# A change to a kernel

A Trainium2 kernel in Tile for eight cores. Each change is traced through the code before it is run; then its result is given, and at the end why.

## The inputs

From the reference program:

~~~python
D_MODEL = 1024
BATCH = 1
SEQ = 512
DEPTH = 1
HEAD_DIM = 64
BLK = 128
RMS_EPS = 1e-6
NSA_HEADS = 8
NSA_KV_GROUPS = 2
NSA_CMP_LEN = 32
NSA_CMP_STRIDE = 16
NSA_CMP_HIDDEN = 256
NSA_SLC_LEN = 64
NSA_N_SEL = 16
NSA_WINDOW = 512
DIL_CONFIGS = ((128, 1), (512, 4), (2048, 16))
DIL_HEADS_PER_GROUP = 4
DIL_HEADS = DIL_HEADS_PER_GROUP * len(DIL_CONFIGS)
D_FF = ((8 * D_MODEL // 3 + 127) // 128) * 128
Q_NSA = NSA_HEADS * HEAD_DIM
KV_NSA = NSA_KV_GROUPS * HEAD_DIM
GATE_NSA = NSA_HEADS * 3
QKV_DIL = DIL_HEADS * HEAD_DIM
IN_DIM = Q_NSA + 6 * KV_NSA + GATE_NSA + 3 * QKV_DIL + 2 * D_MODEL
DIL_OUT = DIL_HEADS_PER_GROUP * HEAD_DIM
kernel_name = "hybrid_nsa_dilated_macaron_block"
_drawn_inputs = setup_float32
def setup_float32(seed: int = 0) -> dict:
    key = jax.random.key(0)
    ks = iter(jax.random.split(key, 32))
    def w(shape, fan_in):
        return jax.random.normal(next(ks), (DEPTH,) + shape, jnp.float32) * fan_in ** -0.5
    def gain():
        return 1.0 + 0.01 * jax.random.normal(next(ks), (DEPTH, D_MODEL), jnp.float32)
    inp = {}
    inp["x"] = jax.random.normal(next(ks), (BATCH, SEQ, D_MODEL), jnp.float32)
    inp["ffn1_pre"] = gain()
    inp["ffn1_post"] = gain()
    inp["ffn1_w_gate"] = w((D_MODEL, D_FF), D_MODEL)
    inp["ffn1_w_up"] = w((D_MODEL, D_FF), D_MODEL)
    inp["ffn1_w_down"] = w((D_FF, D_MODEL), D_FF)
    inp["mix_pre"] = gain()
    inp["mix_post"] = gain()
    inp["w_in"] = w((D_MODEL, IN_DIM), D_MODEL)
    inp["nsa_pe_k"] = 0.1 * jax.random.normal(next(ks), (DEPTH, NSA_CMP_LEN, HEAD_DIM), jnp.float32)
    inp["nsa_w_ck1"] = w((NSA_CMP_LEN * HEAD_DIM, NSA_CMP_HIDDEN), NSA_CMP_LEN * HEAD_DIM)
    inp["nsa_w_ck2"] = w((NSA_CMP_HIDDEN, HEAD_DIM), NSA_CMP_HIDDEN)
    inp["nsa_pe_v"] = 0.1 * jax.random.normal(next(ks), (DEPTH, NSA_CMP_LEN, HEAD_DIM), jnp.float32)
    inp["nsa_w_cv1"] = w((NSA_CMP_LEN * HEAD_DIM, NSA_CMP_HIDDEN), NSA_CMP_LEN * HEAD_DIM)
    inp["nsa_w_cv2"] = w((NSA_CMP_HIDDEN, HEAD_DIM), NSA_CMP_HIDDEN)
    inp["w_nsa_o"] = w((Q_NSA, D_MODEL), Q_NSA)
    inp["w_dil_o"] = w((DIL_OUT, D_MODEL), DIL_OUT)
    inp["w_mix_out"] = w((D_MODEL, D_MODEL), D_MODEL)
    inp["ffn2_pre"] = gain()
    inp["ffn2_post"] = gain()
    inp["ffn2_w_gate"] = w((D_MODEL, D_FF), D_MODEL)
    inp["ffn2_w_up"] = w((D_MODEL, D_FF), D_MODEL)
    inp["ffn2_w_down"] = w((D_FF, D_MODEL), D_FF)
    return inp
def setup_float32(seed=0):
    import zlib
    import numpy as np
    out = dict(_drawn_inputs(seed))
    spreads = {}
    factors = {'ffn1_pre': 6.258,
     'ffn1_post': 8.0,
     'mix_pre': 5.249,
     'mix_post': 47.695,
     'nsa_pe_k': 8.0,
     'ffn2_pre': 64.0,
     'ffn2_post': 64.0,
     'nsa_pe_v': 8.0}
    for name, (base, spread) in spreads.items():
        noise = np.random.default_rng([zlib.crc32(name.encode()), seed]).standard_normal(out[name].shape)
        drawn = base * np.exp(spread * noise) if base else spread * noise
        out[name] = __import__('jax').numpy.asarray(drawn.astype(out[name].dtype))
    for name, factor in factors.items():
        out[name] = (out[name] * factor).astype(out[name].dtype)
    return out
def setup_inputs():
    return {k: jnp.asarray(v).astype(jnp.bfloat16) for k, v in setup_float32(0).items()}
~~~

## The kernel

This version passes the check below.

~~~python
import numpy as np
import ml_dtypes
import concourse.bass as bass
from concourse import mybir
AF = mybir.ActivationFunctionType
ALU = mybir.AluOpType
AX = mybir.AxisListType
BF = mybir.dt.bfloat16
F32 = mybir.dt.float32
F16 = mybir.dt.float16
I32 = mybir.dt.int32
HS = 2.0 ** -6
G8 = [list(range(8))]
NEG = -1.0e30
EPS = 1e-6
RC = (1.87659903, -1.25210246, 0.37550364)
CORES = ("core_a", "core_b", "hbm")
QN, KS, KW, KD0, QD, KD1, KD2, QKW = 0, 256, 512, 768, 1024, 1408, 1536, 1664
def input_shard_spec():
    return {
        "ffn1_w_gate": (None, None, CORES),
        "ffn1_w_up": (None, None, CORES),
        "ffn1_w_down": (None, CORES, None),
        "ffn2_w_gate": (None, None, CORES),
        "ffn2_w_up": (None, None, CORES),
        "ffn2_w_down": (None, CORES, None),
        "w_nsa_o": (None, None, CORES),
        "w_dil_o": (None, None, CORES),
    }
def _tok():
    p = np.arange(256)
    R, j = p // 32, p % 32
    return 4 * (32 * (R % 2) + j) + R // 2
def _consts():
    bf = ml_dtypes.bfloat16
    t = _tok()
    c0 = np.zeros((128, 128 + 1024 + 128), np.float32)
    c0[:, :128] = np.eye(128)
    for qb in range(2):
        tq = t[qb * 128:(qb + 1) * 128]
        m = np.where(t[None, :] <= tq[:, None], 0.0, NEG)
        for br in range(2):
            c0[:, 128 + (qb * 2 + br) * 256: 128 + (qb * 2 + br + 1) * 256] = m
        for half in range(2):
            ce = 16 * np.arange(32) + 31
            mc = np.where((ce[None, :] <= (tq + 256 * half)[:, None]) & (np.arange(32) < 31)[None, :], 0.0, NEG)
            o = 128 + 1024 + (half * 2 + qb) * 32
            c0[:, o:o + 32] = mc
    c1 = np.zeros((2, 128, 1536), np.float32)
    for b in range(2):
        tq = t[b * 128:(b + 1) * 128]
        d = tq[:, None] - t[None, :]
        c1[b, :, 0:256] = np.where((d >= 0) & (d <= 128), 0.0, NEG)
        do = tq[:, None] - tq[None, :]
        g1 = np.where((do >= 0) & (do % 4 == 0), 0.0, NEG)
        g2 = np.where((do >= 0) & (do % 16 == 0), 0.0, NEG)
        c1[b, :, 256:384] = g1
        c1[b, :, 384:512] = g2
        dA = d + 256
        c1[b, :, 512:768] = np.where((dA >= 0) & (dA <= 128), 0.0, NEG)
        c1[b, :, 768:1024] = c1[b, :, 0:256]
        c1[b, :, 1024:1152] = np.where(do % 4 == 0, 0.0, NEG)
        c1[b, :, 1152:1280] = g1
        c1[b, :, 1280:1408] = np.where(do % 16 == 0, 0.0, NEG)
        c1[b, :, 1408:1536] = g2
    c2 = np.zeros((8, 2, 4, QKW), np.float32)
    c3 = np.zeros((1, 32), np.float32)
    c3[0] = 16.0 * np.arange(32) - 240.0
    sl12 = (2.0 ** (-8.0 * np.arange(1, 13) / 12)).astype(np.float32)
    rnd = lambda a: np.asarray(a, np.float32).astype(np.float16).astype(np.float32)
    for r in range(8):
        j, b = r // 2, r % 2
        for h in range(2):
            kp = (t + 256 * h - 256).astype(np.float32)
            own = kp[b * 128:(b + 1) * 128]
            c2[r, h, 0, QN:QN + 256] = 2.0 ** -(r + 1)
            c2[r, h, 0, KS:KS + 256] = kp
            c2[r, h, 0, KW:KW + 256] = kp
            for o, k in ((KD0, kp), (KD1, own), (KD2, own)):
                n = len(k)
                c2[r, h, 0, o:o + n] = k
                c2[r, h, 1, o:o + n] = k
                c2[r, h, 2, o:o + n] = 1.0
                c2[r, h, 3, o:o + n] = 1.0
            for g in range(3):
                s = sl12[4 * g + j]
                shi = rnd(s)
                slo = rnd(s - shi)
                u = -s * own
                uhi = rnd(u)
                o = QD + g * 128
                c2[r, h, 0, o:o + 128] = shi
                c2[r, h, 1, o:o + 128] = slo
                c2[r, h, 2, o:o + 128] = uhi
                c2[r, h, 3, o:o + 128] = rnd(u - uhi)
    return c0.astype(bf), c1.astype(bf), c2.astype(np.float16), c3.astype(np.float16)
def kernel(tc, ins, outs):
    nc = tc.nc
    PE, DVE, ACT, POOL, SP = nc.tensor, nc.vector, nc.scalar, nc.gpsimd, nc.sync
    out = outs[0]
    pid = nc.partition_id()
    c0, c1, c2, c3 = _consts()
    dc0 = nc.inline_tensor(c0, name="cst0")
    dc1 = nc.inline_tensor(c1, name="cst1")
    dc2 = nc.inline_tensor(c2, name="cst2")
    dc3 = nc.inline_tensor(c3, name="cst3")
    from contextlib import ExitStack
    with ExitStack() as es:
        wp = es.enter_context(tc.sbuf_pool(name="w", bufs=1))
        sp = es.enter_context(tc.sbuf_pool(name="s", bufs=1))
        rp = es.enter_context(tc.sbuf_pool(name="r", bufs=2))
        pp = es.enter_context(tc.psum_pool(name="ps", bufs=1))
        def ps(tag, shape, dt=F32, bufs=2):
            return pp.tile(shape, dt, name="p_" + tag, tag=tag, bufs=bufs)
        xs = sp.tile([64, 1024], BF, name="xs")
        xv = ins["x"][0].rearrange("(h i j c) d -> c i h j d", h=2, i=2, j=32, c=4)
        for h in range(2):
            (SP, ACT)[h].dma_start(out=xs[32 * h:32 * h + 32, :],
                         in_=xv[bass.ds(pid // 2, 1), bass.ds(pid % 2, 1), h].rearrange("a b j d -> (a b j) d"))
        ident = wp.tile([128, 128], BF, name="ident")
        ACT.dma_start(out=ident[:], in_=dc0[:, 0:128])
        ident = ident[:]
        id16 = wp.tile([128, 128], F16, name="id16")
        DVE.tensor_copy(id16[:], ident)
        gl = wp.tile([128, 128], BF, name="gl")
        gn = ["ffn1_pre", "ffn1_post", "mix_pre", "mix_post", "ffn2_pre", "ffn2_post"]
        DVE.memset(gl[:], 0.0)
        gl0 = wp.tile([8, 128], BF, name="gl0")
        ACT.dma_start(out=gl0[:], in_=ins[gn[0]][0].rearrange("(a b) -> a b", b=128))
        def load_gl(ev):
            for i, n in enumerate(gn):
                load(gl[8 * i:8 * i + 8, :], ins[n][0].rearrange("(a b) -> a b", b=128), ev)
            load(gl[48:64, :], ins["nsa_pe_k"][0].rearrange("(a l) d -> a (l d)", l=2), ev)
            load(gl[64:80, :], ins["nsa_pe_v"][0].rearrange("(a l) d -> a (l d)", l=2), ev)
        def load(out, in_, ev=None):
            d = SP.dma_start(out=out, in_=in_)
            if ev is not None:
                tc.add_manual_dep(d.ins, ev.ins.name,
                                  mybir.DependencyInfo(mybir.DependencyClass.Sync, mybir.DependencyReason.DATA), reason="load order")
        def ffn_tiles(pre):
            return (wp.tile([128, 8, 352], BF, name=pre + "g", tag="fwg"), wp.tile([128, 8, 352], BF, name=pre + "u", tag="fwu"),
                    wp.tile([128, 3, 1024], BF, name=pre + "d", tag="fwd"))
        def load_gu(pre, W, ev=None):
            load(W[0][:], ins[pre + "_w_gate"][0].rearrange("(k p) c -> p k c", p=128), ev)
            load(W[1][:], ins[pre + "_w_up"][0].rearrange("(k p) c -> p k c", p=128), ev)
        def load_d(pre, W, ev=None):
            load(W[2][:, 0:2, :], ins[pre + "_w_down"][0, 0:256].rearrange("(k p) c -> p k c", p=128), ev)
            load(W[2][0:96, 2, :], ins[pre + "_w_down"][0, 256:352], ev)
        w1 = ffn_tiles("ffn1")
        load_gu("ffn1", w1)
        win = ins["w_in"][0].rearrange("(k p) c -> p k c", p=128)
        def kvo(s):
            return 512 + 128 * s + 64 * (pid // 4)
        def dlo(s, g):
            return 1304 + 768 * s + 256 * g + 64 * (pid // 2)
        WTc = [(pid * 64, kvo(2)), (kvo(4), dlo(1, 0)), (kvo(0), kvo(1)),
               (dlo(0, 0), dlo(0, 1)), (dlo(0, 2), dlo(1, 1)), (dlo(1, 2),)]
        WT = [wp.tile([128, 8, 64 * len(c)], BF, name=f"wt{i}") for i, c in enumerate(WTc)]
        def load_wt(i, ev):
            for u, o in enumerate(WTc[i]):
                load(WT[i][:, :, 64 * u:64 * u + 64], win[:, :, bass.ds(o, 64)], ev)
        WV = wp.tile([128, 8, 323], BF, name="wv")
        def load_wv(ev):
            for d, o, n in ((0, kvo(3), 64), (64, kvo(5), 64), (128, dlo(2, 0), 64), (192, 1280 + 3 * pid, 3),
                            (195, dlo(2, 1), 64), (259, dlo(2, 2), 64)):
                load(WV[:, :, d:d + n], win[:, :, bass.ds(o, n)], ev)
        wck, wcv = wp.tile([128, 16, 256], BF, name="wck"), wp.tile([128, 16, 256], BF, name="wcv")
        wc2 = wp.tile([128, 2, 2, 64], BF, name="wc2")
        def load_wc(kv, ev):
            load((wck, wcv)[kv][:], ins[("nsa_w_ck1", "nsa_w_cv1")[kv]][0].rearrange("(k p) c -> p k c", p=128), ev)
            load(wc2[:, kv], ins[("nsa_w_ck2", "nsa_w_cv2")[kv]][0].rearrange("(k p) c -> p k c", p=128), ev)
        QK = [sp.tile([68, QKW], F16, name=f"qk{h}") for h in range(2)]
        kc = sp.tile([65, 32], F16, name="kc")
        DVE.memset(kc[0:64, :], 0.0)
        cst = wp.tile([128, 1280], BF, name="cst")
        dm = wp.tile([128, 1536], BF, name="dm")
        def load_masks(ev):
            for h in range(2):
                load(QK[h][64:68, :], dc2[bass.ds(pid, 1), h].rearrange("a r c -> (a r) c"), ev)
            load(kc[64:65, :], dc3[:, :], ev)
            load(cst[:, 128:1280], dc0[:, 128:1280], ev)
            load(dm[:], dc1[bass.ds(pid % 2, 1)].rearrange("a p c -> (a p) c"), ev)
        WM = wp.tile([128, 8, 2, 128], BF, name="wm")
        wno = wp.tile([128, 8, 128], BF, name="wno")
        wmx = wp.tile([128, 8, 1024], BF, name="wmx")
        def load_wm(ev):
            for u in range(2):
                load(WM[:, :, u, :], win[:, :, bass.ds(3608 + 1024 * u + pid * 128, 128)], ev)
            load(wno[0:64], ins["w_nsa_o"][0].rearrange("(h d) c -> d h c", d=64), ev)
            load(wno[64:128, 0:4], ins["w_dil_o"][0].rearrange("(h d) c -> d h c", d=64), ev)
        def load_wmx(ev):
            for u in range(4):
                load(wmx[:, 2 * u:2 * u + 2], ins["w_mix_out"][0, 256 * u:256 * u + 256].rearrange("(k p) c -> p k c", p=128), ev)
        ones = wp.tile([128, 128], BF, name="ones")
        DVE.memset(ones[:], 1.0)
        epsr = wp.tile([1, 2, 2, 32], BF, name="epsr")
        for i, sc in enumerate((1.0, HS * HS)):
            v = 1024 * EPS * sc
            hi = float(np.float32(v).astype(ml_dtypes.bfloat16))
            DVE.memset(epsr[:, i, 0, :], hi)
            DVE.memset(epsr[:, i, 1, :], v - hi)
        gT = wp.tile([128, 48], F32, name="gT")
        g0T = wp.tile([128, 8], F32, name="g0T")
        T2 = []
        for i in range(2):
            t = sp.tile([128, 32 + 512 + 4], F16, name=f"t2{i}")
            POOL.memset(t[:, 0:32], 0.0)
            POOL.memset(t[64:128, 540:548], 0.0)
            T2.append(t)
        def gains0():
            p = ps("t", [128, 8], BF)
            PE.transpose(p[:], gl0[:], ident[0:8, 0:8])
            DVE.tensor_copy(g0T[:], p[:])
        def gains():
            glt = ps("t", [128, 128], BF)
            PE.transpose(glt[:], gl[:], ident)
            DVE.tensor_scalar(out=gT[:], in0=glt[:, 0:48], scalar1=32.0 * RC[2], scalar2=None, op0=ALU.mult)
            for i in (1, 5):
                DVE.tensor_scalar(out=gT[:, 8 * i:8 * i + 8], in0=gT[:, 8 * i:8 * i + 8], scalar1=0.5, scalar2=None, op0=ALU.mult)
            for i in range(2):
                DVE.tensor_copy(T2[i][:, 0:32:2], glt[:, 48 + 16 * i:64 + 16 * i])
        gk = sp.tile([128, 2, 2, 32], BF, name="gk")
        POOL.memset(gk[:], 0.0)
        xT = [sp.tile([128, 8, 32], F32, name=f"xT{h}") for h in range(2)]
        def first_norm():
            sq = rp.tile([64, 1024], BF, name="xsq", tag="xsq", bufs=1)
            ss = rp.tile([64, 1], F32, name="xss")
            ACT.activation(sq[:], xs[:], AF.Square, accum_out=ss[:])
            DVE.tensor_scalar(out=ss[:], in0=ss[:], scalar1=1.0 / 1024, scalar2=EPS, op0=ALU.mult, op1=ALU.add)
            r = rsq(ss[:], 1, "x")
            xn = sp.tile([64, 1024], F16, name="xn")
            DVE.tensor_scalar(out=xn[:], in0=xs[:], scalar1=r[:], scalar2=RC[2], op0=ALU.mult, op1=ALU.mult)
            tp = ps("t", [128, 8, 64], F16)
            for d in range(8):
                PE.transpose(tp[:, d, :], xn[:, 128 * d:128 * d + 128], id16[0:64, 0:64])
            hs = []
            for h in range(2):
                hh = sp.tile([128, 8, 32], F16, name=f"ha{h}")
                DVE.tensor_tensor(out=hh[:], in0=tp[:, :, 32 * h:32 * h + 32], in1=bc_t(g0T[:]), op=ALU.mult)
                hs.append(hh)
            return hs
        def load_state():
            xp = ps("t", [128, 8, 64], BF)
            for d in range(8):
                PE.transpose(xp[:, d, :], xs[:, 128 * d:128 * d + 128], ident[0:64, 0:64])
            for h in range(2):
                DVE.tensor_copy(xT[h][:], xp[:, :, 32 * h:32 * h + 32])
        def bc_t(ap):
            return ap.unsqueeze(2).to_broadcast([128, 8, 32])
        def rsq(ss, n, nm):
            p = ss.shape[0]
            y, a, b = (rp.tile([p, n], F32, name=k + nm, tag=k) for k in ("ny", "na", "nb"))
            DVE.tensor_scalar(out=y[:].bitcast(I32), in0=ss.bitcast(I32), scalar1=-0.5, scalar2=float(0x5f3759df), op0=ALU.mult, op1=ALU.add)
            DVE.tensor_tensor(out=a[:], in0=y[:], in1=y[:], op=ALU.mult)
            DVE.tensor_tensor(out=b[:], in0=a[:], in1=ss, op=ALU.mult)
            DVE.scalar_tensor_tensor(out=a[:], in0=b[:], scalar=RC[1] / RC[2], in1=b[:], op0=ALU.add, op1=ALU.mult)
            DVE.scalar_tensor_tensor(out=y[:], in0=a[:], scalar=RC[0] / RC[2], in1=y[:], op0=ALU.add, op1=ALU.mult)
            return y
        def rstd(src, nm, kind=0):
            sq = rp.tile([128, 8, 32], BF, name="sq" + nm, tag="sq")
            ACT.activation(sq[:], src, AF.Square)
            yield
            ss = ps("r", [128, 32])
            for i in range(2):
                PE.matmul(ss[:], ones[0:1, :], epsr[:, kind, i, :], start=(i == 0), stop=False)
            for d in range(8):
                PE.matmul(ss[:], ones[:], sq[:, d, :], start=False, stop=(d == 7))
            return rsq(ss[:], 32, nm)
        def gmul(src, gi, nm):
            t = rp.tile([128, 8, 32], F32, name="gm" + nm, tag="gm")
            DVE.tensor_tensor(out=t[:], in0=src, in1=bc_t(gT[:, 8 * gi:8 * gi + 8]), op=ALU.mult)
            return t
        def bc_d(r):
            return r[:].unsqueeze(1).to_broadcast([128, 8, 32])
        def pre_norm(h, gi, nm, dt):
            r = yield from rstd(xT[h][:], nm)
            g = gmul(xT[h][:], gi, nm)
            hh = sp.tile([128, 8, 32], dt, name="h" + nm)
            DVE.tensor_tensor(out=hh[:], in0=g[:], in1=bc_d(r), op=ALU.mult)
            return hh
        def post_norm(h, f, gi, nm, kind=0):
            r = yield from rstd(f, nm, kind)
            g = gmul(f, gi, nm)
            y = rp.tile([128, 8, 32], F32, name="y" + nm, tag="yy", bufs=1)
            DVE.tensor_tensor(out=y[:], in0=g[:], in1=bc_d(r), op=ALU.mult)
            DVE.tensor_tensor(out=xT[h][:], in0=xT[h][:], in1=y[:], op=ALU.add)
        junk = wp.tile([128, 512], BF, name="junk")
        DVE.memset(junk[:], 1.0)
        def warm(n, cols=512):
            p = ps("mm", [128, 512])
            for _ in range(n):
                PE.matmul(p[:, 0:cols], ones[:], junk[:, 0:cols], start=True, stop=True)
        class Co:
            def __init__(self, g):
                self.g, self.v, self.done = g, None, False
            def step(self, n=1):
                for _ in range(n):
                    if not self.done:
                        try:
                            next(self.g)
                        except StopIteration as e:
                            self.v, self.done = e.value, True
                return self
            def end(self):
                while not self.done:
                    self.step()
                return self.v
        def coll(out_ap, in_ap, stream, **kw):
            with tc.collective(replica_groups=G8, shared_outs=[out_ap], sems=1, stream=stream) as cc:
                (s,) = cc.sems
                inc = cc.remote_dma_broadcast_einops(out_ap, in_ap, remote_sem=s, **kw)
                cc.wait_inc(s, inc, acquire=[out_ap])
        def gather_h(hh, h, nm, dt):
            if nm[0] == "b":
                o = sp.tile([128, 8, 256], dt, name="hg" + nm)
                coll(o[:].rearrange("p k (r t) -> p k r t", t=32), hh[:], f"s{h}", repeat="R p k t -> S p k R t")
                return o
            o = sp.tile([128, 8, 8, 32], dt, name="hg" + nm, tag=f"hga{h}")
            coll(o[:].rearrange("p r k t -> p r (k t)"), hh[:].rearrange("p k t -> p (k t)"), f"s{h}", repeat="R p f -> S p R f")
            return o
        def ffn(hg, W, h, nm, dt, hook=None):
            wg, wu, wd = W
            hid = sp.tile([128, 3, 256], dt, name="hid" + nm, tag=f"hid{h}")
            for ct in range(3):
                m = 128 if ct < 2 else 96
                gu = ps("mm" if ct < 2 else "s", [128, 2, 256])
                for k in range(8):
                    mm = PE.matmul(gu[0:m, 0, :], wg[:, k, 128 * ct:128 * ct + m], hg[:, :, k, :], start=(k == 0), stop=(k == 7))
                    if hook and ct == 0 and k == 0:
                        hook(mm)
                yield
                for k in range(8):
                    PE.matmul(gu[0:m, 1, :], wu[:, k, 128 * ct:128 * ct + m], hg[:, :, k, :], start=(k == 0), stop=(k == 7))
                sg = rp.tile([128, 256], F32, name="sg" + nm, tag="sg")
                ACT.activation(sg[0:m], gu[0:m, 0, :], AF.Silu)
                DVE.scalar_tensor_tensor(out=hid[0:m, ct, :], in0=gu[0:m, 1, :], scalar=HS if dt is F16 else 1.0, in1=sg[0:m], op0=ALU.mult, op1=ALU.mult)
                yield
            snd = sp.tile([128, 8, 8, 32], dt, name="sd" + nm, tag=f"sd{h}")
            def down(o, dp, cts):
                for e in range(2):
                    d = 2 * dp + e
                    for ct in cts:
                        m = 128 if ct < 2 else 96
                        PE.matmul(o[:, e, :], wd[0:m, ct, 128 * d:128 * d + 128], hid[0:m, ct, :], start=(ct == 0), stop=(ct == 2))
            def send(o, dp):
                ov = snd[:, :, 2 * dp:2 * dp + 2, :].rearrange("p s d t -> p d s t")
                iv = o[:].rearrange("p d (s t) -> p d s t", t=32)
                ACT.activation(ov, iv, AF.Copy)
            oo = [ps("mm", [128, 2, 256]) for _ in range(2)]
            for ct in range(2):
                for dp in range(2):
                    for e in range(2):
                        d = 2 * dp + e
                        PE.matmul(oo[dp][:, e, :], wd[:, ct, 128 * d:128 * d + 128], hid[:, ct, :], start=(ct == 0 and e == 0), stop=False)
            yield
            for dp in range(2):
                for e in range(2):
                    d = 2 * dp + e
                    PE.matmul(oo[dp][:, e, :], wd[0:96, 2, 128 * d:128 * d + 128], hid[0:96, 2, :], start=False, stop=(e == 1))
                send(oo[dp], dp)
            yield
            for dp in range(2, 4):
                o = ps("s", [128, 2, 256])
                down(o, dp, range(3))
                send(o, dp)
                yield
            rcv = sp.tile([128, 8, 256], dt, name="rc" + nm, tag=f"rc{h}")
            coll(rcv[:], snd[:].rearrange("p s d t -> p s (d t)"), f"s{h}", rearrange="R p S f -> S p R f")
            return rcv
        def reduce(rcv, which, hook=None):
            f = ps("r", [128, 8, 32])
            for r in range(8):
                mm = PE.matmul(f[:].rearrange("p d t -> p (d t)"), id16[:] if which < 2 else ident, rcv[:, r, :], start=(r == 0), stop=(r == 7))
                if hook and r == 0:
                    hook(mm)
            return f
        Vt, Vo, TG, MG = [None] * 2, [None] * 2, [None] * 2, [None] * 2
        def proj(hg, h, hook=None):
            ho = sp.tile([128, 8, 128], F16, name=f"ho{h}")
            DVE.tensor_copy(ho[:], hg[:, :, bass.ds((pid % 2) * 128, 128)])
            q = QK[h]
            def evac(i, dst, src, scale=None, off=0):
                if i % 2 == 0:
                    ACT.activation(dst, src, AF.Copy, scale=1.0 if scale is None else scale)
                elif scale is not None:
                    DVE.tensor_scalar(out=dst, in0=src, scalar1=scale, scalar2=None, op0=ALU.mult)
                else:
                    DVE.tensor_copy(dst, src)
            for i in range(2, -1, -1):
                p = ps("mm", [128, 256])
                for k in range(8):
                    mm = PE.matmul(p[:], WT[i][:, k, :], hg[:, k, :], start=(k == 0), stop=(k == 7))
                    if hook and i == 2 and k == 0:
                        hook(mm)
                yield
                if i == 0:
                    evac(0, q[0:64, QN:QN + 256], p[0:64], 0.125)
                    evac(1, q[0:64, KS:KS + 256], p[64:128])
                elif i == 1:
                    evac(0, q[0:64, KW:KW + 256], p[0:64])
                    evac(1, q[0:64, KD0:KD0 + 256], p[64:128])
                else:
                    for kv in range(2):
                        src = p[64 * kv:64 * kv + 64].rearrange("p (c i) -> p c i", c=4)
                        b0 = 32 + 256 * h
                        d0 = T2[kv][0:64, b0:b0 + 256].rearrange("p (i c) -> p c i", c=4)
                        evac(kv, d0, src)
                        d1 = T2[kv][64:128, b0 - 1:b0 + 255].rearrange("p (i c) -> p c i", c=4)
                        evac(kv + 1, d1, src)
            Vt[h] = sp.tile([128, 2, 192], BF, name=f"v{h}")
            TG[h] = sp.tile([128, 2, 3], F32, name=f"tg{h}")
            for blk in range(2):
                p = ps("mm", [128, 195])
                for k in range(8):
                    PE.matmul(p[:], hg[:, k, 128 * blk:128 * blk + 128], WV[:, k, 0:195], start=(k == 0), stop=(k == 7))
                yield
                evac(blk, Vt[h][:, blk, :], p[:, 0:192])
                ACT.activation(TG[h][:, blk, 0:2], p[:, 193:195], AF.Tanh, scale=0.5)
                ACT.activation(TG[h][:, blk, 2:3], p[:, 192:193], AF.Tanh, scale=0.5)
            Vo[h] = sp.tile([128, 128], BF, name=f"vo{h}")
            p = ps("mm", [128, 3, 128])
            for i in range(3):
                m = 128 if i < 2 else 64
                for k in range(8):
                    PE.matmul(p[0:m, i, :], WT[3 + i][:, k, :], ho[:, k, :], start=(k == 0), stop=(k == 7))
            yield
            evac(0, q[0:64, QD:QD + 128], p[0:64, 0], 0.125)
            evac(1, q[0:64, QD + 128:QD + 256], p[64:128, 0], 0.125)
            evac(0, q[0:64, QD + 256:QD + 384], p[0:64, 1], 0.125)
            evac(1, q[0:64, KD1:KD1 + 128], p[64:128, 1])
            evac(0, q[0:64, KD2:KD2 + 128], p[0:64, 2])
            p = ps("mm", [128, 128])
            for k in range(8):
                PE.matmul(p[:], ho[:, k, :], WV[:, k, 195:323], start=(k == 0), stop=(k == 7))
            evac(1, Vo[h][:], p[:])
            yield
        def merge_gates(hg, h):
            MG[h] = sp.tile([128, 2, 256], F32, name=f"mg{h}")
            p = ps("mm", [128, 2, 256])
            for u in range(2):
                for k in range(8):
                    PE.matmul(p[:, u, :], WM[:, k, u, :], hg[:, k, :], start=(k == 0), stop=(k == 7))
                yield
            ACT.activation(MG[h][:], p[:], AF.Tanh, scale=0.5)
        vc = [None] * 2
        pe_sb = sp.tile([128, 2, 2], F32, name="pe_sb")
        def compress(h):
            n = 17 if h == 0 else 16
            st = 0 if h == 0 else 17 * 16
            hp = ps("mm", [128, 2, 2, n])
            for kv, w in enumerate((wck, wcv)):
                for hh in range(2):
                    for lp in range(16):
                        PE.matmul(hp[:, kv, hh, :], w[:, lp, 128 * hh:128 * hh + 128],
                                  T2[kv][:, st + 2 * lp: st + 2 * lp + 16 * (n - 1) + 1:16], start=(lp == 0), stop=(lp == 15))
            if h == 0:
                DVE.tensor_copy(pe_sb[:], hp[:, :, :, 0])
                src, nb, c_0 = hp[:, :, :, 2:17], 15, 0
            else:
                src, nb, c_0 = hp[:], 16, 15
            u = rp.tile([128, 2, 2, nb], F32, name="cu", tag=f"cu{h}")
            DVE.tensor_tensor(out=u[:], in0=src, in1=pe_sb[:].unsqueeze(3).to_broadcast([128, 2, 2, nb]), op=ALU.add)
            a = rp.tile([128, 2, 2, nb], F32, name="ca", tag=f"ca{h}")
            DVE.scalar_tensor_tensor(out=a[:], in0=u[:], scalar=0.044715, in1=u[:], op0=ALU.mult, op1=ALU.mult)
            DVE.scalar_tensor_tensor(out=a[:], in0=a[:], scalar=1.0, in1=u[:], op0=ALU.add, op1=ALU.mult)
            th = rp.tile([128, 2, 2, nb], F32, name="cth", tag=f"cth{h}")
            ACT.activation(th[:], a[:], AF.Tanh, scale=0.7978845608028654)
            DVE.scalar_tensor_tensor(out=gk[:, :, :, c_0:c_0 + nb], in0=th[:], scalar=1.0, in1=u[:], op0=ALU.add, op1=ALU.mult)
            yield
            kp = ps("mm", [64, 64 + 64])
            nv = 16 if h == 0 else 32
            for hh in range(2):
                PE.matmul(kp[0:64, 0:nb], wc2[:, 0, hh, :], gk[:, 0, hh, c_0:c_0 + nb], start=(hh == 0), stop=(hh == 1))
            for hh in range(2):
                PE.matmul(kp[0:nv, 64:128], gk[:, 1, hh, 0:nv], wc2[:, 1, hh, :], start=(hh == 0), stop=(hh == 1))
            DVE.tensor_scalar(out=kc[0:64, c_0:c_0 + nb], in0=kp[0:64, 0:nb], scalar1=0.5, scalar2=None, op0=ALU.mult)
            vc[h] = sp.tile([nv, 64], BF, name=f"vc{h}")
            DVE.tensor_scalar(out=vc[h][:], in0=kp[0:nv, 64:128], scalar1=0.5, scalar2=None, op0=ALU.mult)
            yield
        osb = [sp.tile([128, 256], BF, name=f"osb{h}") for h in range(2)]
        for h in range(2):
            POOL.memset(osb[h][64:128, 128:256], 0.0)
        def attn_nsa(h):
            q = QK[h]
            nk = 256 * (h + 1)
            ncb = 16 if h == 0 else 32
            nblk = 2 * (h + 1)
            PTs = sp.tile([128, 2 * nblk, 256], BF, name=f"pt{h}")
            PTc = sp.tile([ncb, 256], BF, name=f"ptc{h}")
            nm = rp.tile([128, 2, 3], F32, name="nm", tag="nm")
            den = rp.tile([128, 2, 3], F32, name="den", tag="den")
            sc = rp.tile([128, 2, 3], F32, name="sc", tag="sc")
            P = [rp.tile([128, 2, 512], BF, name="P", tag="P") for _ in range(2)]
            Pc = [rp.tile([128, 32], BF, name="Pc", tag="Pc") for _ in range(2)]
            qsl = [slice(QN + 128 * qb, QN + 128 * qb + 128) for qb in range(2)]
            def mx(out, in_):
                DVE.tensor_reduce(out=out, in_=in_, axis=AX.X, op=ALU.max, negate=True)
            def weights(b, c):
                DVE.tensor_scalar(out=den[:, b, c], in0=den[:, b, c], scalar1=1e-30, scalar2=None, op0=ALU.max)
                DVE.reciprocal(sc[:, b, c], den[:, b, c])
                DVE.scalar_tensor_tensor(out=sc[:, b, c], in0=TG[h][:, b, c], scalar=1.0, in1=sc[:, b, c], op0=ALU.add, op1=ALU.mult)
            def scale_p(qb):
                weights(slice(qb, qb + 1), slice(0, 2))
                for br in range(2):
                    DVE.tensor_scalar(out=P[qb][:, br, 0:nk], in0=P[qb][:, br, 0:nk], scalar1=sc[:, qb, br:br + 1], scalar2=0.25, op0=ALU.mult, op1=ALU.mult)
            for qb in range(2):
                qs = qsl[qb]
                if h == 0:
                    S = ps("s", [128, 2, 256])
                    PE.matmul(S[:].rearrange("p a b -> p (a b)"), ident, cst[:, 128 + qb * 512:128 + qb * 512 + 512], start=True, stop=False)
                    PE.matmul(S[:, 0], q[0:65, qs], q[0:65, KS:KS + 256], start=False, stop=False)
                    PE.matmul(S[:, 1], q[0:65, qs], q[0:65, KW:KW + 256], start=False, stop=True)
                    mx(nm[:, qb, 0:2], S[:])
                    for br in range(2):
                        ACT.activation(P[qb][:, br, 0:nk], S[:, br], AF.Exp, bias=nm[:, qb, br:br + 1], accum_out=den[:, qb, br:br + 1])
                    scale_p(qb)
                    yield
                else:
                    for br in range(2):
                        S = ps("s", [128, 512])
                        ko = KS if br == 0 else KW
                        PE.matmul(S[:, 0:256], q[0:65, qs], QK[0][0:65, ko:ko + 256], start=True, stop=True)
                        PE.matmul(S[:, 256:512], ident, cst[:, 128 + (2 * qb + br) * 256:128 + (2 * qb + br + 1) * 256], start=True, stop=False)
                        PE.matmul(S[:, 256:512], q[0:65, qs], q[0:65, ko:ko + 256], start=False, stop=True)
                        mx(nm[:, qb, br:br + 1], S[:])
                        ACT.activation(P[qb][:, br, 0:nk], S[:], AF.Exp, bias=nm[:, qb, br:br + 1], accum_out=den[:, qb, br:br + 1])
                        if br == 1:
                            scale_p(qb)
                        yield
            Sc = ps("r", [128, 2, ncb])
            for qb in range(2):
                mo = 128 + 1024 + (2 * h + qb) * 32
                PE.matmul(Sc[:, qb], ident, cst[:, mo:mo + ncb], start=True, stop=False)
                PE.matmul(Sc[:, qb], q[0:65, qsl[qb]], kc[0:65, 0:ncb], start=False, stop=True)
            mx(nm[:, :, 2], Sc[:])
            DVE.tensor_scalar(out=nm[:, :, 2], in0=nm[:, :, 2], scalar1=1.0e20, scalar2=None, op0=ALU.min)
            for qb in range(2):
                ACT.activation(Pc[qb][:, 0:ncb], Sc[:, qb], AF.Exp, bias=nm[:, qb, 2:3], accum_out=den[:, qb, 2:3])
            weights(slice(0, 2), 2)
            for qb in range(2):
                DVE.tensor_scalar(out=Pc[qb][:, 0:ncb], in0=Pc[qb][:, 0:ncb], scalar1=sc[:, qb, 2:3], scalar2=0.25, op0=ALU.mult, op1=ALU.mult)
            yield
            for br in range(2):
                for k2 in range(h + 1):
                    ptp = ps("t", [128, 2, 256], BF)
                    for qb in range(2):
                        for kk in range(2):
                            kb = 2 * k2 + kk
                            PE.transpose(ptp[:, kk, 128 * qb:128 * qb + 128], P[qb][:, br, 128 * kb:128 * kb + 128], ident)
                    i = br * nblk + 2 * k2
                    (DVE.tensor_copy if (br + k2) % 2 == 0 else ACT.copy)(PTs[:, i:i + 2, :], ptp[:])
                    yield
            ptcp = ps("t", [ncb, 256], BF)
            for qb in range(2):
                PE.transpose(ptcp[:, 128 * qb:128 * qb + 128], Pc[qb][:, 0:ncb], ident)
            DVE.tensor_copy(PTc[:], ptcp[:])
            yield
            o = ps("r", [64, 256])
            for i in range(2 * nblk):
                br, kb = i // nblk, i % nblk
                PE.matmul(o[:], Vt[kb // 2][:, kb % 2, 64 * br:64 * br + 64], PTs[:, i, :], start=(i == 0), stop=False)
            PE.matmul(o[:], vc[h][:], PTc[:], start=False, stop=True)
            ACT.copy(osb[h][0:64, :], o[:])
            yield
        def attn_dil(h):
            q = QK[h]
            n = 512 * (h + 1)
            nm = rp.tile([128, 2], F32, name="dnm", tag="dnm")
            den = rp.tile([128, 2], F32, name="dden", tag="dden")
            P = sp.tile([128, n], BF, name=f"dP{h}")
            Q = lambda g: q[0:68, QD + 128 * g:QD + 128 * g + 128]
            Ss = []
            if h == 0:
                S = ps("s", [128, 512])
                PE.matmul(S[:], ident, dm[:, 0:512], start=True, stop=False)
                PE.matmul(S[:, 0:256], Q(0), q[0:68, KD0:KD0 + 256], start=False, stop=False)
                PE.matmul(S[:, 256:384], Q(1), q[0:68, KD1:KD1 + 128], start=False, stop=False)
                PE.matmul(S[:, 384:512], Q(2), q[0:68, KD2:KD2 + 128], start=False, stop=True)
                Ss.append(S)
            else:
                q0 = QK[0]
                for u in range(2):
                    S = ps("s", [128, 512])
                    PE.matmul(S[:], ident, dm[:, 512 + 512 * u:1024 + 512 * u], start=True, stop=False)
                    if u == 0:
                        PE.matmul(S[:, 0:256], Q(0), q0[0:68, KD0:KD0 + 256], start=False, stop=False)
                        PE.matmul(S[:, 256:512], Q(0), q[0:68, KD0:KD0 + 256], start=False, stop=True)
                    else:
                        PE.matmul(S[:, 0:128], Q(1), q0[0:68, KD1:KD1 + 128], start=False, stop=False)
                        PE.matmul(S[:, 128:256], Q(1), q[0:68, KD1:KD1 + 128], start=False, stop=False)
                        PE.matmul(S[:, 256:384], Q(2), q0[0:68, KD2:KD2 + 128], start=False, stop=False)
                        PE.matmul(S[:, 384:512], Q(2), q[0:68, KD2:KD2 + 128], start=False, stop=True)
                    Ss.append(S)
            for u in range(h + 1):
                DVE.tensor_reduce(out=nm[:, u:u + 1], in_=Ss[u][:], axis=AX.X, op=ALU.max, negate=True)
            if h == 1:
                DVE.tensor_tensor(out=nm[:, 0:1], in0=nm[:, 0:1], in1=nm[:, 1:2], op=ALU.min)
            for u in range(h + 1):
                ACT.activation(P[:, 512 * u:512 * u + 512], Ss[u][:], AF.Exp, bias=nm[:, 0:1], accum_out=den[:, u:u + 1])
            if h == 1:
                DVE.tensor_tensor(out=den[:, 0:1], in0=den[:, 0:1], in1=den[:, 1:2], op=ALU.add)
            DVE.tensor_scalar(out=den[:, 0:1], in0=den[:, 0:1], scalar1=1e-30, scalar2=None, op0=ALU.max)
            DVE.reciprocal(den[:, 1:2], den[:, 0:1])
            DVE.tensor_scalar(out=P[:], in0=P[:], scalar1=den[:, 1:2], scalar2=0.5, op0=ALU.mult, op1=ALU.mult)
            nb = 4 * (h + 1)
            PT = sp.tile([128, nb, 128], BF, name=f"dpt{h}")
            yield
            for u in range(h + 1):
                ptp = ps("t", [128, 4, 128], BF)
                for i in range(4):
                    PE.transpose(ptp[:, i, :], P[:, 512 * u + 128 * i:512 * u + 128 * i + 128], ident)
                (DVE.tensor_copy if u == 0 else ACT.copy)(PT[:, 4 * u:4 * u + 4, :], ptp[:])
                yield
            if h == 0:
                vs = [Vt[0][:, 0, 128:192], Vt[0][:, 1, 128:192], Vo[0][:, 0:64], Vo[0][:, 64:128]]
            else:
                vs = [Vt[0][:, 0, 128:192], Vt[0][:, 1, 128:192], Vt[1][:, 0, 128:192], Vt[1][:, 1, 128:192],
                      Vo[0][:, 0:64], Vo[1][:, 0:64], Vo[0][:, 64:128], Vo[1][:, 64:128]]
            o = ps("r", [64, 128])
            for i in range(nb):
                PE.matmul(o[:], vs[i], PT[:, i, :], start=(i == 0), stop=(i == nb - 1))
            DVE.tensor_copy(osb[h][64:128, 0:128], o[:])
            yield
        def gather_o(h):
            og = sp.tile([128, 8, 256], BF, name=f"og{h}")
            coll(og[:], osb[h][:], f"s{h}", repeat="R p f -> S p R f")
            return og
        def out_proj(og, h, hook):
            yn = ps("mm", [128, 256])
            yd = ps("mm", [128, 256])
            for r in range(8):
                mm = PE.matmul(yn[:], wno[0:64, r, :], og[0:64, r, :], start=(r == 0), stop=(r == 7))
            for b in range(2):
                for j in range(4):
                    PE.matmul(yd[:, 128 * b:128 * b + 128], wno[64:128, j, :], og[64:128, 2 * j + b, 0:128], start=(j == 0), stop=(j == 3))
            y = sp.tile([128, 8, 32], BF, name=f"ysb{h}")
            with tc.high_priority():
                a = rp.tile([128, 256], F32, name="ya", tag="ya", bufs=1)
                bb = rp.tile([128, 256], F32, name="yb", tag="yb", bufs=1)
                DVE.scalar_tensor_tensor(out=a[:], in0=MG[h][:, 0, :], scalar=1.0, in1=yn[:], op0=ALU.add, op1=ALU.mult)
                DVE.scalar_tensor_tensor(out=bb[:], in0=MG[h][:, 1, :], scalar=1.0, in1=yd[:], op0=ALU.add, op1=ALU.mult)
                DVE.tensor_tensor(out=y[:].rearrange("p a b -> p (a b)"), in0=a[:], in1=bb[:], op=ALU.add)
            yr = sp.tile([128, 8, 32], BF, name=f"yr{h}")
            coll(yr[:], y[:], f"s{h}", rearrange="R p S f -> S p R f")
            yield
            f = ps("r", [128, 8, 32])
            for d in range(8):
                for r in range(8):
                    mm = PE.matmul(f[:, d, :], wmx[:, r, 128 * d:128 * d + 128], yr[:, r, :], start=(r == 0), stop=(r == 7))
                    if hook and d + r == 0:
                        hook(mm)
            return f
        def final(h):
            xb = sp.tile([128, 8, 32], BF, name=f"xb{h}")
            DVE.tensor_copy(xb[:], xT[h][:])
            tp = ps("t", [32, 1024], BF)
            for d in range(8):
                PE.transpose(tp[:, 128 * d:128 * d + 128], xb[:, d, :], ident)
            xo = sp.tile([32, 1024], BF, name=f"xo{h}")
            ACT.copy(xo[:], tp[:])
            xg = (wp.tile([32, 8, 1024], BF, name="xg0", tag="wmx") if h == 0 else sp.tile([32, 8, 1024], BF, name="xg1"))
            coll(xg[:], xo[:], f"s{h}", repeat="R p f -> S p R f")
            ov = out[0].rearrange("(h i j c) d -> h j c i d", h=2, i=2, j=32, c=4)[h]
            for c in range(4):
                SP.dma_start(out=ov[:, c], in_=xg[:, 2 * c:2 * c + 2, :])
        order = es.enter_context(tc.manual_schedule(engines={mybir.EngineType.PE, mybir.EngineType.SP}))
        warm(14)
        gains0()
        H0 = [gather_h(hh, h, f"a{h}", F16) for h, hh in enumerate(first_norm())]
        load_state()
        load_d("ffn1", w1)
        load_wt(2, None)
        def g1(ev):
            load_gl(ev)
            for i in (1, 0, 3, 4, 5):
                load_wt(i, ev)
        def g2(ev):
            load_wv(ev)
            load_masks(ev)
        def g3(ev):
            load_wc(0, ev)
            load_wc(1, ev)
        def g4(ev):
            load_wm(ev)
            load_wmx(ev)
        def g5(ev):
            load_gu("ffn2", w2, ev)
            load_d("ffn2", w2, ev)
        w2 = ffn_tiles("ffn2")
        def mid(h, which, f, gi, nm, dt, hook=None, kind=0):
            with tc.high_priority():
                if which is not None:
                    f = reduce(f, which, hook)
            for g in (post_norm(h, f[:], gi, "p" + nm, kind), pre_norm(h, gi + 1, nm, dt)):
                while True:
                    try:
                        with tc.high_priority():
                            next(g)
                    except StopIteration as e:
                        hh = e.value
                        break
                    yield
            return gather_h(hh, h, nm, dt)
        rA = Co(ffn(H0[0], w1, 0, "a0", F16, g1)).end()
        fB = Co(ffn(H0[1], w1, 1, "a1", F16)).step(1)
        gains()
        fB.step(2)
        mA = Co(mid(0, 0, rA, 1, "b0", F16, g2, 1)).step(1)
        fB.step(1)
        mA.step(1)
        fB.step(3)
        hA = mA.end()
        rB = fB.end()
        pA = Co(proj(hA, 0, g3)).step(2)
        mB = Co(mid(1, 1, rB, 1, "b1", F16, None, 1)).step(1)
        pA.step(2)
        mB.step(1)
        pA.step(3)
        hB = mB.end()
        pA.end()
        cA, nA, dA = Co(compress(0)), Co(attn_nsa(0)), Co(attn_dil(0))
        cA.step(1)
        nA.step(2)
        dA.step(1)
        cA.end()
        nA.step(1)
        pB = Co(proj(hB, 1, g4)).step(1)
        nA.step(2)
        dA.step(1)
        pB.step(1)
        nA.end()
        dA.end()
        ogA = gather_o(0)
        pB.end()
        cB, nB, dB = Co(compress(1)), Co(attn_nsa(1)), Co(attn_dil(1))
        cB.step(1)
        nB.step(2)
        gA, gB = Co(merge_gates(hA, 0)), Co(merge_gates(hB, 1))
        gA.end()
        cB.end()
        nB.step(2)
        oA = Co(out_proj(ogA, 0, g5)).step(1)
        dB.step(1)
        nB.step(1)
        gB.step(1)
        nB.step(2)
        fA = oA.end()
        nB.step(2)
        mA = Co(mid(0, None, fA, 3, "c0", BF)).step(1)
        dB.step(2)
        nB.step(1)
        mA.step(1)
        dB.end()
        nB.end()
        ogB = gather_o(1)
        h2A = mA.end()
        gB.end()
        oB = Co(out_proj(ogB, 1, None)).step(1)
        fA = Co(ffn(h2A, w2, 0, "c0", BF)).step(1)
        fB = oB.end()
        mB = Co(mid(1, None, fB, 3, "c1", BF)).step(1)
        fA.step(2)
        mB.step(1)
        fA.step(3)
        h2B = mB.end()
        rA = fA.end()
        fB = Co(ffn(h2B, w2, 1, "c1", BF)).step(2)
        def last(h, r):
            yield from post_norm(h, reduce(r, 2 + h)[:], 5, f"pc{h}")
            yield
            final(h)
        lA = Co(last(0, rA)).step(1)
        fB.step(1)
        lA.step(1)
        fB.step(3)
        lA.end()
        rB = fB.end()
        Co(last(1, rB)).end()
~~~

## The check

Each version is built for the chip and then run in the instruction-level simulator with its race detector on. The run must end, and the outputs must be finite and agree with the reference within bounds. A version can fail by a data race, a semaphore race, a deadlock, NaN or inf, wrong values, a read of memory that it has not written, or a refusal by the build. The simulator fills memory that was never written with NaN and refuses most reads of bytes that still belong to an earlier tile. Tile gives a tile its slot at its first write; tiles of one tag take their slots in the order in which the code first writes them, while other ready work may be reordered; a deadlock over slots is found when the kernel is built.

## Change 1, to the kernel above

~~~diff
--- before.py
+++ after.py
@@ -186,6 +186,7 @@
         def load_wm(ev):
             for u in range(2):
                 load(WM[:, :, u, :], win[:, :, bass.ds(3608 + 1024 * u + pid * 128, 128)], ev)
+        def load_wno(ev):
             load(wno[0:64], ins["w_nsa_o"][0].rearrange("(h d) c -> d h c", d=64), ev)
             load(wno[64:128, 0:4], ins["w_dil_o"][0].rearrange("(h d) c -> d h c", d=64), ev)
         def load_wmx(ev):
@@ -276,8 +277,11 @@
             r = yield from rstd(xT[h][:], nm)
             g = gmul(xT[h][:], gi, nm)
             hh = sp.tile([128, 8, 32], dt, name="h" + nm)
-            DVE.tensor_tensor(out=hh[:], in0=g[:], in1=bc_d(r), op=ALU.mult)
+            ev = DVE.tensor_tensor(out=hh[:], in0=g[:], in1=bc_d(r), op=ALU.mult)
+            if nm in after:
+                after[nm](ev)
             return hh
+        after = {}
         def post_norm(h, f, gi, nm, kind=0):
             r = yield from rstd(f, nm, kind)
             g = gmul(f, gi, nm)
@@ -664,10 +668,12 @@
             for c in range(4):
                 SP.dma_start(out=ov[:, c], in_=xg[:, 2 * c:2 * c + 2, :])
         order = es.enter_context(tc.manual_schedule(engines={mybir.EngineType.PE, mybir.EngineType.SP}))
-        warm(14)
+        warm(20)
         gains0()
+        warm(5)
         H0 = [gather_h(hh, h, f"a{h}", F16) for h, hh in enumerate(first_norm())]
         load_state()
+        warm(10)
         load_d("ffn1", w1)
         load_wt(2, None)
         def g1(ev):
@@ -680,9 +686,11 @@
         def g3(ev):
             load_wc(0, ev)
             load_wc(1, ev)
+            load_wm(ev)
         def g4(ev):
-            load_wm(ev)
+            load_wno(ev)
             load_wmx(ev)
+        after["b1"] = g4
         def g5(ev):
             load_gu("ffn2", w2, ev)
             load_d("ffn2", w2, ev)
@@ -711,36 +719,43 @@
         fB.step(3)
         hA = mA.end()
         rB = fB.end()
+        warm(6)
+        cA, nA, dA = Co(compress(0)), Co(attn_nsa(0)), Co(attn_dil(0))
+        cB, nB, dB = Co(compress(1)), Co(attn_nsa(1)), Co(attn_dil(1))
+        gA, gB = Co(merge_gates(hA, 0)), None
         pA = Co(proj(hA, 0, g3)).step(2)
         mB = Co(mid(1, 1, rB, 1, "b1", F16, None, 1)).step(1)
         pA.step(2)
+        nA.step(1)
         mB.step(1)
-        pA.step(3)
+        pA.step(1)
+        nA.step(1)
+        pA.end()
+        cA.step(1)
+        dA.step(1)
         hB = mB.end()
-        pA.end()
-        cA, nA, dA = Co(compress(0)), Co(attn_nsa(0)), Co(attn_dil(0))
-        cA.step(1)
-        nA.step(2)
-        dA.step(1)
+        gA.step(1)
         cA.end()
         nA.step(1)
-        pB = Co(proj(hB, 1, g4)).step(1)
+        gA.end()
+        pB = Co(proj(hB, 1)).step(1)
+        gB = Co(merge_gates(hB, 1))
         nA.step(2)
+        pB.step(1)
         dA.step(1)
         pB.step(1)
         nA.end()
         dA.end()
         ogA = gather_o(0)
+        pB.step(1)
+        nB.step(2)
+        pB.step(1)
+        nB.step(2)
         pB.end()
-        cB, nB, dB = Co(compress(1)), Co(attn_nsa(1)), Co(attn_dil(1))
         cB.step(1)
-        nB.step(2)
-        gA, gB = Co(merge_gates(hA, 0)), Co(merge_gates(hB, 1))
-        gA.end()
+        dB.step(1)
+        oA = Co(out_proj(ogA, 0, g5)).step(1)
         cB.end()
-        nB.step(2)
-        oA = Co(out_proj(ogA, 0, g5)).step(1)
-        dB.step(1)
         nB.step(1)
         gB.step(1)
         nB.step(2)
~~~

### Trace

1. Hunks in order.
 - `load_wm` is split: WM stays, the two wno loads go to the new `load_wno`.
 - `pre_norm` keeps the DVE instruction that writes `hh` and calls `after[nm](ev)` where the name is present.
 - `warm(14)` becomes `warm(20)`, with `warm(5)` and `warm(10)` added (PE, PSUM tag "mm").
 - `load_wm` moves into `g3`; `g4` becomes wno plus wmx and hangs on `after["b1"]`.
 - The main sequence is reordered: `warm(6)` is added, the generators are created earlier, `nA`, `cA`, `dA` are interleaved with `pA` and `mB`, and `nB` with `pB`. Tags touched include "mm", "s", "r", "t", and rp tags "nm", "den", "sc", "P", "Pc". Tiles touched include QK, Vt, TG, kc, gk.

2. Names. `after = {}` is bound inside `kernel` after the definition of `pre_norm`, but before any generator runs, so the closure finds it. `after["b1"] = g4` is set before `mid(1, 1, rB, 1, "b1", ...)` reaches its `pre_norm(h, gi + 1, nm, dt)`, where nm is "b1". `post_norm` receives "pb1" and does not consult `after`. For "b0", "c0" and "c1", `nm in after` is false. `gB = None` is replaced by `Co(merge_gates(hB, 1))` before `gB.step(1)`. The names close.

3. The loads. `load` issues on SP, adding a Sync dependency on `ev.ins`. In `g3`, ev is the first PE matmul of `proj(hA, 0)`, so WM is traced there; `gA.step(1)` reads `WM[:, k, u, :]` later in the trace. In `g4`, ev is the DVE write of `hb1`, traced within `hB = mB.end()`, before `out_proj` reads wno and wmx. The SP order is g3's loads, then g4's, then g5's. Does g4's wait close a cycle? `hb1` depends on `reduce(rB)`, its norms and their PE matmuls, none of which needs wno, wmx or the FFN2 weights. WM sits ahead of wno on SP. No cycle shows here.

4. The warm calls. Each takes one "mm" tile, written with `start=True, stop=True` and read by nobody. `warm(20)` reads `ones` and `junk`, both memset earlier in the trace. Taking slots of a two-buffer tag with no later reader delays work only. Closed.

5. Generator creation. `Co(...)` runs no body until `step`, so building `compress(0)`, `attn_nsa(0)` and their h=1 versions early allocates nothing. `merge_gates(hA, 0)` takes `hA`, already bound by `hA = mA.end()`. Closed.

6. Now `nA.step(1)` placed after `pA.step(2)`, `mB.step(1)`, `pA.step(2)`. The question is whether `proj` has by then written everything that the first section of `attn_nsa(0)` reads. Running `proj(hA, 0, g3)`:
 - step 1: matmuls for i=2, then `yield`.
 - step 2: evacuation of i=2 into T2, matmuls for i=1, `yield`.
 - step 3: evacuation of i=1 into KW and KD0, matmuls for i=0, `yield`.
 - step 4: evacuation of i=0 into QN and KS; then `Vt[h] = sp.tile(...)` and `TG[h] = sp.tile(...)`; blk=0 matmuls into `p`; `yield`.
 So four steps leave QN, KS and KW traced as written. Row 64 of QK comes from `load_masks` in `g2`, earlier. The score matmuls `q[0:65, qs]` against KS and KW have their writers.

7. The rest of that section for qb=0: `mx(nm[:, 0, 0:2], S[:])`, two Exp activations writing `P[0]` and `den[:, 0, br]`, then `scale_p(0)` before the `yield`. `scale_p(0)` calls `weights(slice(0, 1), slice(0, 2))`, whose third line is `in0=TG[h][:, b, c]`, that is `TG[0][:, 0:1, 0:2]`. Who writes those bytes? Only `ACT.activation(TG[h][:, blk, 0:2], p[:, 193:195], AF.Tanh, scale=0.5)`, which stands after the `yield` in the blk loop. For blk=0 it runs in step 5.

8. Step 5 is the `pA.step(1)` that follows `mB.step(1)`, after `nA.step(1)`. `TG[0]` is therefore not `None` (step 4 created the tile, so Python raises nothing), but it has had no write in the trace. The DVE `scalar_tensor_tensor` is its first access. Tile orders a read after writes traced before it; here there is none, and the later ACT write can only be ordered behind the read. Could PE's manual schedule rescue it? It fixes the PE and SP order only, and does not turn a later write into a producer. `TG[0]` is an `sp.tile` of its own, so no older tile supplies the value.

9. The second trip. `pA.step(1)` makes step 5: it writes TG blk 0 and issues blk=1 matmuls. The next `nA.step(1)` covers qb=1, whose `scale_p(1)` reads `TG[0][:, 1:2, 0:2]`. That is written in step 6, inside the following `pA.end()`. So qb=1 also reads one step too early. Before the change, `nA.step(2)` stood after `pA.end()`, which covered both.

10. The same look at h=1. `pB` receives three single steps before `ogA = gather_o(0)`, then one more: four. `nB.step(2)` runs qb=0 with br=0 and br=1. The scores have QN, KS and KW. At br=1 `scale_p(0)` reads `TG[1][:, 0:1, 0:2]`, but the blk=0 Tanh is in step 5. Then `pB.step(1)` makes five, and `nB.step(2)` reads blk 1, written in step 6. The same off-by-one recurs.

11. Remaining places. `cA.step(1)` follows `pA.end()`, so T2 is complete. `dA.step(1)` reads QD, KD0, KD1 and KD2, all evacuated. `nA.step(1)` after `cA.end()` handles Sc with `kc` written. `gA` holds one "mm" slot across `cA.end()`, whose `kp` can take the other once DVE has read `hp`; no cycle. `nB`'s "P" tiles are written after `nA.step(2)` has traced the last readers of `nA`'s. `dB.step(1)` comes after `pB.end()`. `out_proj(ogA, 0)` reads `MG[0]`, written in `gA.end()`.

12. Weighing. The deciding fault is the read of `TG[0]` block 0 before any instruction has written it, repeated for block 1 and for `TG[1]`. It is fixed by trace order, hence present on every schedule. Since a tile gets its slot at its first write, the read also precedes the tile's slot; the printed lines do not show whether the builder reports that itself, gets stuck on the slot, or lets the simulator meet never-written bytes (NaN). A read of never-written memory describes it most directly; a build-time deadlock is the lesser alternative, and NaN downstream would be the consequence. The forecast is failure by a read of unwritten memory.

Verdict before the run: it reads memory that it has not written, or goes out of bounds (chance of passing: 4 in 100).

### Result

The version read memory that it had not written, or went out of bounds.

~~~text
concourse.bass_interp.WorkerFailure: Worker process crashed during simulation: 1 (exit code 1), 2 (exit code 1), 3 (exit code 1), 4 (exit code 1), 5 (exit code 1), 6 (exit code 1), 7 (exit code 1), 8 (exit code 1)
Worker 1 raised RuntimeError: Attempt to read data for sbuf tensor tg0_634 (id: 86) accessed memory that's uninitialized
(The other workers' errors are in this exception's `raised`, and on stderr.)
~~~

## Trying a fix

Steps 7 to 10 of the trace found it: worker 1's `tg0_634` is `TG[0]`, read by `scale_p` before its Tanh. Running each block's evacuation and Tanh before the loop's `yield` supplies both blocks for both `h`, and keeps the new interleaving of matmuls.

~~~diff
--- before.py
+++ after.py
@@ -418,8 +418,8 @@
                 for k in range(8):
                     PE.matmul(p[:], hg[:, k, 128 * blk:128 * blk + 128], WV[:, k, 0:195], start=(k == 0), stop=(k == 7))
-                yield
                 evac(blk, Vt[h][:, blk, :], p[:, 0:192])
                 ACT.activation(TG[h][:, blk, 0:2], p[:, 193:195], AF.Tanh, scale=0.5)
                 ACT.activation(TG[h][:, blk, 2:3], p[:, 192:193], AF.Tanh, scale=0.5)
+                yield
             Vo[h] = sp.tile([128, 128], BF, name=f"vo{h}")
             p = ps("mm", [128, 3, 128])
~~~

Step 4 of `proj` now writes block 0 of `TG[h]` and step 5 block 1, so each `scale_p` follows its writer for both `h`. The number of yields and the PE and SP orders stay the same, and no tile is added. Only ACT and DVE evacuations move earlier in the trace, after their matmuls. What remains is a fault elsewhere in the reordering that the first one hid; the other first reads have earlier writers. Chance of passing: 91 in 100.

The patched version passed the check.

The run confirms that the moved `yield` closes the reads for both blocks and both halves; the patched version was not run on a chip. It cures the fault: each gate write is now traced before its reader. PE and SP order stay as the change set them. Given up is only the later trace place of each block's evacuations. The `yield` in the i loop still precedes its evacuations, but no reader is stepped into that gap here.

## Why change 1 failed

Tile orders a read only after writes traced before it, so a write traced later can give that read no value. The message agrees with this rule: it names `tg0_634`, whose only writers are traced after the read. Before the change `pA.end()` and `pB.end()` stood before the first steps of `nA` and `nB`.

A chip would be harmed (not run): by the code's order the gate values are written only after the read, so the weights would use whatever bytes lie there.

The trace in hindsight. The forecast was right. Steps 6 to 8 decided it, and they hold; steps 9 and 10 also recount correctly.

Step 12 left open whether the builder reports the read, sticks on the slot, or the simulator meets unwritten bytes. The result settles this: the version was built and the simulator refused the read. The patched version also orders the reads of steps 9 and 10, and its pass shows no second fault behind the first.

To carry over. When a generator-based kernel's steps are re-interleaved, count the yields and check on which side of each yield the evacuation stands, since a consumer stepped in between may read a tile that is created but not yet written.
